# A change to a kernel

A Trainium2 kernel in raw Bass. Each change is traced through the code before it is run; then its result is given, and at the end why.

## The inputs

From the reference program:

~~~python
D_MODEL = 1024
BATCH = 1
SEQ = 512
DEPTH = 1
GRID_W = 64
MEM_LEN = 256
HEAD_DIM = 64
NA_HEADS = 8
NA_WIDTH = NA_HEADS * HEAD_DIM
CONV_WIDTH = D_MODEL - NA_WIDTH
MIX_WIDTH = NA_WIDTH + CONV_WIDTH
CONV_K = 3
NA_WIN_ROWS = 8
NA_WIN_COLS = 16
MEM_HEADS = 4
MEM_HEAD_DIM = 128
MEM_WIDTH = MEM_HEADS * MEM_HEAD_DIM
N_EXPERTS = 16
EC_CAPACITY_FACTOR = 2
EXPERT_FF = 2048
LN_EPS = 1e-5
DN_ALPHA = (2 * DEPTH) ** 0.25
DN_BETA = (8 * DEPTH) ** -0.25
kernel_name = "hybrid_na2d_shortconv_memxattn_ecmoe"
_drawn_inputs = setup_inputs
def setup_inputs(seed: int = 0) -> dict:
    key = jax.random.key(seed)
    ks = jax.random.split(key, 20)
    nrm = lambda k, shape, scale: jax.random.normal(k, shape, jnp.float32) * scale
    L = DEPTH
    return {
        "x": nrm(ks[0], (BATCH, SEQ, D_MODEL), 1.0),
        "mem": nrm(ks[1], (BATCH, MEM_LEN, D_MODEL), 1.0),
        "w_in": nrm(ks[2], (L, D_MODEL, 3 * NA_WIDTH + 3 * CONV_WIDTH), D_MODEL ** -0.5),
        "na_rpb": nrm(ks[3], (L, NA_HEADS, 2 * NA_WIN_ROWS - 1, 2 * NA_WIN_COLS - 1), 0.1),
        "conv_w": nrm(ks[4], (L, CONV_K, CONV_WIDTH), CONV_K ** -0.5),
        "w_mix_out": nrm(ks[5], (L, MIX_WIDTH, D_MODEL), MIX_WIDTH ** -0.5 * DN_BETA),
        "ln1_g": 1.0 + nrm(ks[6], (L, D_MODEL), 0.02),
        "ln1_b": nrm(ks[7], (L, D_MODEL), 0.02),
        "w_mem_q": nrm(ks[8], (L, D_MODEL, MEM_WIDTH), D_MODEL ** -0.5),
        "w_mem_k": nrm(ks[9], (L, D_MODEL, MEM_WIDTH), D_MODEL ** -0.5),
        "w_mem_v": nrm(ks[10], (L, D_MODEL, MEM_WIDTH), D_MODEL ** -0.5),
        "w_mem_out": nrm(ks[11], (L, MEM_WIDTH, D_MODEL), MEM_WIDTH ** -0.5 * DN_BETA),
        "ln2_g": 1.0 + nrm(ks[12], (L, D_MODEL), 0.02),
        "ln2_b": nrm(ks[13], (L, D_MODEL), 0.02),
        "w_router": nrm(ks[14], (L, D_MODEL, N_EXPERTS), D_MODEL ** -0.5),
        "w_exp_gate": nrm(ks[15], (L, N_EXPERTS, D_MODEL, EXPERT_FF), D_MODEL ** -0.5),
        "w_exp_up": nrm(ks[16], (L, N_EXPERTS, D_MODEL, EXPERT_FF), D_MODEL ** -0.5),
        "w_exp_down": nrm(ks[17], (L, N_EXPERTS, EXPERT_FF, D_MODEL), EXPERT_FF ** -0.5 * DN_BETA),
        "ln3_g": 1.0 + nrm(ks[18], (L, D_MODEL), 0.02),
        "ln3_b": nrm(ks[19], (L, D_MODEL), 0.02),
    }
def setup_inputs(seed=0):
    import zlib
    import numpy as np
    out = dict(_drawn_inputs(seed))
    spreads = {}
    factors = {'na_rpb': 8.0,
     'ln1_b': 2.804,
     'ln3_g': 24.741,
     'ln3_b': 24.153,
     'ln2_g': 2.678,
     'ln2_b': 3.719}
    for name, (base, spread) in spreads.items():
        noise = np.random.default_rng([zlib.crc32(name.encode()), seed]).standard_normal(out[name].shape)
        drawn = base * np.exp(spread * noise) if base else spread * noise
        out[name] = __import__('jax').numpy.asarray(drawn.astype(out[name].dtype))
    for name, factor in factors.items():
        out[name] = (out[name] * factor).astype(out[name].dtype)
    return out
~~~

## The kernel

This version passes the check below. Parts that the changes do not touch are left out, as marked.

~~~python
from contextlib import ExitStack
import concourse.bass as bass
import numpy as np
from concourse import mybir
F32 = mybir.dt.float32
F32R = mybir.dt.float32r
ALU = mybir.AluOpType
ACT = mybir.ActivationFunctionType
AX = mybir.AxisListType.X
P = 128
D, S, M = 1024, 512, 256
KT, TT, MT = D // P, S // P, M // P
# ... lines 13 to 19 stand in the diff
ALPHA = float(2 ** 0.25)
EPS = 1e-5
FMIN = float(np.finfo(np.float32).min)
SLOT = 4096
SLOTS = 8
FIRST = 3
EXTRA = 8
# ... lines 27 to 37 stand in the diff
    c[:, C_ID:C_ID + P] = i[:, None] == i[None, :]
# ... lines 39 to 66 stand in the diff
OUT_SLOT = ((1, 2), (4, 5))
MQ_GROUPS = 4
# ... lines 69 to 75 stand in the diff
            return ctx.enter_context(nc.sbuf_tensor(name, [P, *shape], F32))
        def sem(name):
            return ctx.enter_context(nc.semaphore(name))
        ring = sb("ring", SLOTS * SLOT)
        res = sb("res", TT, D)
        xT = sb("xT", KT, S)
        yt = sb("yt", SLOT)
        work = sb("work", 6 * 512)
        kv = sb("kv", 2048)
        ln = sb("ln", 2, D)
        cst = sb("cst", C_N)
        cw = sb("cw", 3, 4)
        wr = sb("wr", KT, E)
        stat = sb("stat", 96)
        def parts(name, tensor, at, *shape):
            return nc.alloc_sbuf_tensor_at(name, [P, *shape], F32R, offset=nc.lookup_mloc(tensor).addr + 4 * at)
        x_hi = parts("x_hi", xT, 0, KT, S)
        x_lo = parts("x_lo", ring, 3 * SLOT, KT, S)
        piece = parts("piece", ring, 2 * SLOT, 2, 2, KT, P)
        y_hi = parts("y_hi", yt, 0, KT, S)
        y_lo = parts("y_lo", ring, 6 * SLOT, KT, S)
        out_w = [[parts(f"out_w{n}{a}", ring, OUT_SLOT[n][a] * SLOT, 2, 4, 512) for a in range(2)] for n in range(2)]
        mq_w = [parts("mq_hi", ring, 7 * SLOT, KT, 512), parts("mq_lo", ring, 0, KT, 512)]
        o_hi = parts("o_hi", yt, 2048, MH, S)
# ... lines 100 to 112 stand in the diff
        pr = [work[:, 1024 + 512 * b:1536 + 512 * b].rearrange("p (j n) -> p j n", j=2) for b in range(2)]
        prT = [work[:, 2048 + 512 * b:2560 + 512 * b].rearrange("p (j n) -> p j n", j=4) for b in range(2)]
        kmT = kv[:, 0:1024].rearrange("p (h m) -> p h m", h=MH)
        vm = kv[:, 1024:2048].rearrange("p (a n) -> p a n", a=MT)
        ident = cst[:, C_ID:C_ID + P]
# ... lines 118 to 130 left out
        afft, chosen, top8 = work[0:E, 0:512], work[0:E, 512:1024], work[0:E, 1024:1032]
        nmax = [stat[:, 2 * b:2 * b + 2] for b in range(2)]
        ssum = [stat[:, 4 + 2 * b:6 + 2 * b] for b in range(2)]
# ... lines 134 to 145 left out
        junk = work[:, 0:D]
        lmax = stat[:, 32:36]
        lsum = stat[:, 36:40]
        lrec = stat[:, 40:44]
# ... lines 150 to 164 stand in the diff
        mo_hi_split, mo_lo_split, mem_hi = sem("mo_hi_split"), sem("mo_lo_split"), sem("mem_hi")
        att_hi, conv_gated, conv_hi, x1_hi = (sem(n) for n in ("att_hi", "conv_gated", "conv_hi", "x1_hi"))
        exp_in = [sem(f"exp_in{s}") for s in range(SLOTS)]
        extra_in = [sem(f"extra_in{n}") for n in range(EXTRAS)]
        half_in, y_started = sem("half_in"), sem("y_started")
        exp_used = sem("exp_used")
        turned = sem("turned")
        turn_kept = [sem(f"turn_kept{b}") for b in range(2)]
# ... lines 173 to 182 stand in the diff
        logits_done, lmaxed, lexped, aff_ready, chosen_ready, ranked = (
            sem(n) for n in ("logits_done", "lmaxed", "lexped", "aff_ready", "chosen_ready", "ranked"))
        half_picked, picked, mixed, mix_kept = (sem(n) for n in ("half_picked", "picked", "mixed", "mix_kept"))
# ... lines 186 to 200 stand in the diff
            n, k = g // 4, OUT_K[g % 4]
            raw = pre_chunk(CH_OUT + n)[:, k:k + 2, :]
# ... lines 203 to 209 stand in the diff
            if first and j == EXTRA:
                return xT[:, :, :].rearrange("p k t -> p (k t)").rearrange("p (k n) -> p k n", k=4)
            s = exp_slot(j, first)
            return ring[:, s * SLOT:(s + 1) * SLOT].rearrange("p (k n) -> p k n", k=4)
# ... lines 214 to 222 left out
        def exp_src(pair, j):
            e, n = 2 * pair + j // CPE, j % CPE
            if n < 8:
                g, w, k = n // 4, (wg_v, wu_v)[n % 2], 4 * (n % 4 // 2)
# ... lines 227 to 241 stand in the diff
                    for h, semaphore in enumerate((half_in, landed)):
                        sp.dma_start(exp_chunk(j, first)[:, 2 * h:2 * h + 2], exp_src(pair, j)[:, 2 * h:2 * h + 2])\
# ... lines 244 to 254 stand in the diff
            load_pre(CH_MK)
            sp.wait_ge(lo_split, 8)
            load_pre(CH_MV)
            sp.wait_ge(lo_split, 12)
            load_pre(5)
            sp.wait_ge(projected, PJ_MV)
            load_pre(6)
            sp.wait_ge(projected, PJ_C)
            load_pre(7)
# ... lines 264 to 269 stand in the diff
            load_pre(CH_MO)
            sp.wait_ge(mq_lo_split, MQ_GROUPS)
            load_exp(0)
            load_exp(1)
            sp.wait_ge(mo_lo_split, MO_GROUPS)
            load_exp(2)
            sp.wait_ge(projected, PJ_MO)
            for m in range(3, 6):
                load_exp(m)
            sp.wait_ge(projected, PJ_MO + 8)
# ... lines 280 to 301 left out
        def _(pool):
# ... lines 303 to 323 left out
            for n in range(3 * TT):
# ... lines 325 to 333 left out
                for g in range(2 * n, min(2 * n + 2, MQ_GROUPS)):
                    k = slice(2 * g, 2 * g + 2)
                    pool.wait_ge(mq_hi_split, g + 1)
                    nc.gpsimd.tensor_tensor(mq_w[1][:, k, :], pre_chunk(CH_MQ)[:, k, :], mq_w[0][:, k, :].bitcast(F32),
                                            ALU.subtract).then_inc(mq_lo_split, 1)
                if n == TT - 1:
                    for h in range(MO_GROUPS):
                        pool.wait_ge(mo_hi_split, h + 1)
                        nc.gpsimd.tensor_tensor(mo_w[1][:, h, :], pre_chunk(CH_MO)[:, h, :],
                                                mo_w[0][:, h, :].bitcast(F32), ALU.subtract).then_inc(mo_lo_split, 1)
        @block.scalar
        def _(act):
            def load_ln(g, b):
# ... lines 347 to 375 stand in the diff
                nc.scalar.activation(dst, pt[n % 2][:, :].rearrange("p (a b) -> p a b", a=4), ACT.Copy)\
                    .then_inc(turn_kept[n % 2], 1)
# ... lines 378 to 426 stand in the diff
            for u in range(NU):
                act.wait_ge(maxed, u + 1)
                if u >= 2:
# ... lines 430 to 436 stand in the diff
                    if n < PJ_MV:
                        keep_proj(n, kmT[:, n - PJ_MK, :], M)
                    elif n < PJ_C:
                        keep_proj(n, vm[:, n - PJ_MV, :])
                    elif n < PJ_H:
                        keep_proj(n, uT[:, n - PJ_C, :])
                    elif n >= PJ_B:
                        act.wait_ge(conv_gated, n - PJ_B + 1)
                        nc.scalar.activation(y_hi[:, 4 + n - PJ_B, :], pj[n % 2][:, :], ACT.Copy).then_inc(conv_hi, 1)
# ... lines 446 to 548 left out
        def _(pe):
            def turn(n, blocks):
                if n >= 2:
                    pe.wait_ge(turn_kept[n % 2], n // 2)
                for a, (src, rows, cols) in enumerate(blocks):
                    mm = nc.tensor.transpose(pt[n % 2][0:cols, a * P:a * P + rows], src, ident[0:rows, 0:rows])
                mm.then_inc(turned, 1)
            def project(n, k, lhs, rhs, width=512):
                if n >= 2:
                    pe.wait_ge(proj_kept[n % 2], n // 2)
                for c in range(k):
                    mm = nc.tensor.matmul(pj[n % 2][:, 0:width], lhs(c), rhs(c), start=c == 0, stop=c == k - 1)
                mm.then_inc(projected, 1)
            def from_x(p):
                n = PIECE_PJ[p]
                hi, lo = piece[:, p % 2, 0], piece[:, p % 2, 1]
                if n >= 2:
# ... lines 566 to 573 stand in the diff
                    mm = nc.tensor.matmul(pj[n % 2][:, :], lo[:, k, :], x_hi[:, k, :], start=False, stop=k == KT - 1)
                mm.then_inc(projected, 1)
# ... lines 576 to 611 stand in the diff
                    t = n - PJ_MV
                    if t == 0:
                        chunk_in(pe, CH_MV)
                    project(n, KT, lambda k: memT[:, k, P * t:P * t + P], lambda k: pre_chunk(CH_MV)[:, k, :])
            def na_scores(u):
                hp, g = divmod(u, 4)
                if u == 0:
# ... lines 619 to 637 stand in the diff
                    for a in range(2):
                        v = vp[:, (g + a) % 4, NAD * (2 * hp + j):NAD * (2 * hp + j) + NAD]
                        mm = nc.tensor.matmul(pv[hp % 2][64 * j:64 * j + 64, P * g:P * g + P], v,
                                              prT[u % 2][:, 2 * j + a, :], start=a == 0, stop=a == 1)
                mm.then_inc(pv_done, 1)
            def turn_probs(n, b, ready):
                pe.wait_ge(probs_ready, ready)
                turn(n, [(pr[b][:, j, P * a:P * a + P], P, P) for j in range(2) for a in range(2)])
            for u in range(NU):
# ... lines 647 to 652 stand in the diff
            na_pv(NU - 1)
            def mix_out(t):
                for c in range(2):
                    n = PJ_OUT + 2 * t + c
                    pe.wait_ge(proj_kept[n % 2], n // 2)
# ... lines 658 to 704 left out
            def mem_scores(v):
                t, hp = divmod(v, 2)
                n = PJ_MQ + 4 * (t // 2) + 3
# ... lines 708 to 714 stand in the diff
                    h = 2 * hp + j
                    mm = nc.tensor.matmul(ps[v % 2][:, M * j:M * j + M], cq[:, h, P * t:P * t + P], kmT[:, h, :],
                                          start=True, stop=True)
                mm.then_inc(scored, 1)
            def mem_pv(v):
                t, hp = divmod(v, 2)
                n = TN_MP + v
                pe.wait_ge(turn_kept[n % 2], n // 2 + 1)
                pe.wait_ge(att_kept[v % 2], 2 + v // 2)
                for j in range(2):
                    for a in range(2):
                        mm = nc.tensor.matmul(pv[v % 2][:, P * j:P * j + P], vm[:, a, P * (2 * hp + j):P * (2 * hp + j) + P],
# ... lines 727 to 795 left out
            def pair(i, first):
# ... lines 797 to 848 left out
                for c in range(2 * TT):
# ... lines 850 to 853 left out
                    mm = nc.tensor.matmul(pv[(c + 1) % 2][:, :], scat[:, t, :], ye[:, 512 * n:512 * n + 512],
# ... lines 855 to 860 left out
        def _(dve):
            links = [0]
            def link(ins):
                links[0] += 1
                ins.then_inc(vec, 1)
                dve.wait_ge(vec, links[0])
            def keep_turn(n, dst):
# ... lines 868 to 892 stand in the diff
                link(nc.vector.reciprocal(rsum[b], ssum[b]))
                for j in range(2):
                    last = nc.vector.tensor_scalar(pr[b][:, j, :], pr[b][:, j, :], rsum[b][:, j:j + 1], None, ALU.mult)
                last.then_inc(probs_ready, 1)
# ... lines 897 to 929 stand in the diff
                        m = n - PJ_H
                        dve.wait_ge(projected, n + 1)
                        dve.wait_ge(proj_kept[(PJ_C + m) % 2], (PJ_C + m) // 2 + 1)
                        nc.vector.tensor_tensor(uT[:, m, :], pj[n % 2][:, :], uT[:, m, :], ALU.mult)\
                            .then_inc(proj_kept[n % 2], 1)
                    elif n >= PJ_B:
                        dve.wait_ge(projected, n + 1)
# ... lines 937 to 965 left out
            def add_half(first, t, a):
# ... lines 967 to 969 left out
                nc.vector.scalar_tensor_tensor(r, r, ALPHA, pj[n % 2][:, :], ALU.mult, ALU.add)\
                    .then_inc(proj_kept[n % 2], 1)
                dve.wait_ge(proj_kept[n % 2], n // 2 + 1)
                link(nc.vector.bn_stats(bn[:, a, :], r))
            def x1_low(t):
                for a in range(2):
                    n = TN_X1 + 2 * t + a
                    dve.wait_ge(x1_hi, 2 * t + a + 1)
                    nc.vector.tensor_tensor(y_lo[:, 4 * a:4 * a + 4, P * t:P * t + P],
# ... lines 979 to 984 stand in the diff
                norm(res, t, t)
                if t:
                    x1_low(t - 1)
            x1_low(TT - 1)
            def mem_max(v):
                b = v % 2
                dve.wait_ge(scored, NU + v + 1)
                dve.wait_ge(exped, 2 * (NU + v - 1))
                link(nc.vector.tensor_reduce(nmax[b], ps[b][:, :].rearrange("p (j n) -> p j n", j=2), AX, ALU.max, negate=True))
                nc.vector.tensor_scalar(nmax[b], nmax[b], float(P) ** -0.5, None, ALU.mult).then_inc(maxed, 1)
            mem_max(0)
            mem_max(1)
            def mem_low(v):
                t, hp = divmod(v, 2)
# ... lines 999 to 1029 left out
            nc.vector.tensor_tensor(aff, lg, per_tile(lmax), ALU.subtract).then_inc(lmaxed, 1)
            dve.wait_ge(lexped, 1)
            link(nc.vector.tensor_reduce(lsum, aff, AX, ALU.add))
            link(nc.vector.reciprocal(lrec, lsum))
            nc.vector.tensor_tensor(aff, aff, per_tile(lrec), ALU.mult).then_inc(aff_ready, 1)
            dve.wait_ge(aff_ready, 1)
# ... lines 1036 to 1047 stand in the diff
            dve.wait_ge(ranked, 1)
            dve.wait_ge(turn_kept[TN_MASK % 2], TN_MASK // 2 + 1)
            link(nc.vector.tensor_tensor(rank.rearrange("p i t e -> p t i e"),
# ... lines 1051 to 1083 left out
            for t in range(TT):
                row, n = y_acc[:, t, :], 2 * TT + t
                if t >= STAT_TILES:
                    for a in range(2):
                        last = nc.vector.bn_stats(bn[:, a, :], y_acc[:, t, 512 * a:512 * a + 512])
# ... lines 1089 to 1095 left out
                else:
                    dve.wait_ge(summed, 3 * t + 3)
                    dve.wait_ge(ln_in, 32 * 3)
                    nc.vector.scalar_tensor_tensor(row, row, minus_mean(t), ln[:, 0, :], ALU.add, ALU.mult)\
                        .then_inc(gained, 1)
                if t >= SCALED_TILES:
# ... lines 1102 to 1118 stand in the diff
    arrays["shape_consts"] = shape_constants()
    args.append(nc.dram_tensor("shape_consts", [P, C_N], F32, kind="ExternalInput").ap())
# ... lines 1121 to 1124 stand in the diff
~~~

## The check

Each version is built for the chip and then run in the instruction-level simulator with its race detector on. The run must end, and the outputs must be finite and agree with the reference within bounds. A version can fail by a data race, a semaphore race, a deadlock, NaN or inf, wrong values, a read of memory that it has not written, or a refusal by the build. The simulator fills memory that was never written with NaN and refuses most reads of bytes that still belong to an earlier tile.

## Change 1, to the kernel above

~~~diff
--- before.py
+++ after.py
@@ -13,7 +13,6 @@
 GRID_W, ROWS = 64, S // 64
 NAH, NAD = 8, 64
 WIN_C = 16
-RPB_R, RPB_C = 15, 31
 MH = 4
 E, CAP, FF = 16, 64, 2048
 PAIRS = E // 2
@@ -27,11 +26,8 @@
 EXTRAS = 2
 CPE = 12
 CPP = 2 * CPE
-RPB_N = NAH * RPB_R * RPB_C
-RPB_PAD = 8
-BSEG = 256
-C_ID, C_TRI, C_ONE, C_RANK, C_MASK = 0, 128, 256, 384, 448
-C_N = C_MASK + 3 * 2 * 16
+C_ID, C_TRI, C_ONE, C_RANK = 0, 128, 256, 384
+C_N = C_RANK + CAP
 def shape_constants():
     c = np.zeros((P, C_N), np.float32)
     i = np.arange(P)
@@ -39,28 +35,19 @@
     c[:, C_TRI:C_TRI + P] = i[:, None] <= i[None, :]
     c[:, C_ONE:C_ONE + P] = 1
     c[:, C_RANK:C_RANK + CAP] = np.arange(1, CAP + 1)
-    x = np.arange(16)
-    cols = [np.where(x < 8, x, 48 + x)] + [16 * n - 8 + x for n in (1, 2, 3)]
-    for kind, g in enumerate((0, 1, 3)):
-        col = 16 * g + i % 16
-        start = np.clip(col - WIN_C // 2, 0, GRID_W - WIN_C)
-        for a in range(2):
-            key = cols[(g + a) % 4]
-            ok = (key[None, :] >= start[:, None]) & (key[None, :] < start[:, None] + WIN_C)
-            c[:, C_MASK + (2 * kind + a) * 16:][:, :16] = np.where(ok, 0, FMIN)
     return c
 KIND = (0, 1, 1, 2)
-BIAS_AT = ((8, 16), (0, 16), (0, 8))
-PJ_MK, PJ_MV, PJ_C, PJ_H, PJ_B, PJ_OUT, PJ_MQ, PJ_MO = 12, 16, 18, 22, 26, 30, 38, 46
-TN_MEM, TN_V, TN_NA, TN_X1, TN_MP, TN_X2, TN_AFF, TN_MASK = 0, 4, 8, 24, 32, 40, 48, 49
+PJ_MK, PJ_MV, PJ_C, PJ_H, PJ_B, PJ_OUT, PJ_MQ, PJ_MO = 8, 12, 14, 18, 22, 26, 34, 42
+TN_NA, TN_X1, TN_MP, TN_X2, TN_AFF, TN_MASK = 0, 16, 24, 32, 40, 41
 NU = 16
 MU = 8
-FILL = [[12, 13], [14, 15], [16], [17]] + [[n] for n in range(PJ_C, PJ_OUT)]
+FILL = [[PJ_MK, PJ_MK + 1], [PJ_MK + 2, PJ_MK + 3], [PJ_MV], [PJ_MV + 1]] + [[n] for n in range(PJ_C, PJ_OUT)]
 CH_MK, CH_MV, CH_OUT, CH_MQ, CH_MO = 3, 4, 8, 10, 11
 PRE_SLOT = (0, 1, 7, 0, 1, 7, 0, 1, 7, 0, 3, 5)
 PIECES = 24
 PIECE_CHUNK = [c for c in (0, 1, 2, 5, 6, 7) for _ in range(4)]
-PIECE_PJ = list(range(12)) + list(range(PJ_C, PJ_OUT))
+V_PIECES = range(8, 12)
+PIECE_PJ = list(range(8)) + [None for _ in V_PIECES] + list(range(PJ_C, PJ_OUT))
 OUT_K = (4, 6, 0, 2)
 OUT_ORDER = [(k + 4) % KT for k in range(KT)]
 POOL_GROUPS, DVE_GROUPS = (0, 1, 4, 5), (2, 3, 6, 7)
@@ -69,7 +56,7 @@
 MO_GROUPS = MH
 STAT_TILES, SCALED_TILES = 3, 2
 MIX = 3 + 8
-def build(nc, x, mem, w_in, na_rpb, conv_w, w_mix_out, ln1_g, ln1_b, w_mem_q, w_mem_k, w_mem_v, w_mem_out,
+def build(nc, x, x_turned, mem_turned, dense, na_bias, conv_w, ln1_g, ln1_b,
           ln2_g, ln2_b, w_router, w_gate, w_up, w_down, ln3_g, ln3_b, consts, out):
     with ExitStack() as ctx:
         def sb(name, *shape):
@@ -100,13 +87,16 @@
         o_lo = parts("o_lo", xT, 0, MH, S)
         mo_w = [parts("mo_hi", ring, SLOT, MH, D), parts("mo_lo", ring, 2 * SLOT, MH, D)]
         na = ring[:, 4 * SLOT:]
-        qz = na[:, 0:4096].rearrange("p (h t) -> p h t", h=NAH)
+        qT = na[:, 0:2048].rearrange("p (h t) -> p h t", h=4)
         kT = na[:, 4096:6144].rearrange("p (h t) -> p h t", h=4)
         vp = na[:, 6144:8192].rearrange("p (a n) -> p a n", a=4)
         memT = na[:, 8192:10240].rearrange("p (k m) -> p k m", k=KT)
         uT = na[:, 10240:12288].rearrange("p (m t) -> p m t", m=4)
-        mem_tok = yt[:, 0:2048].rearrange("p (t d) -> p t d", t=MT)
-        rpb_win = ln[:, :, :].rearrange("p a d -> p (a d)").rearrange("p (h n) -> p h n", h=NAH)
+        x_raw = na[:, 4096:8192].rearrange("p (k t) -> p k t", k=KT)
+        bias_room = [res[:, :, :].rearrange("p t d -> p (t d)"), ln[:, :, :].rearrange("p a d -> p (a d)")]
+        bias = [bias_room[0][:, 2048 * n:2048 * n + 2048].rearrange("p (h n) -> p h n", h=NAH) for n in range(2)]
+        bias.append(bias_room[1].rearrange("p (h n) -> p h n", h=NAH))
+        edge_x = [parts(f"edge_x{n}", yt, 1024 * n, KT, P) for n in range(2)]
         taps_out = yt[:, 2048:4096].rearrange("p (m t) -> p m t", m=4)
         cq = yt[:, 0:2048].rearrange("p (h t) -> p h t", h=MH)
         sc = [work[:, 512 * b:512 * b + 512].rearrange("p (j n) -> p j n", j=2) for b in range(2)]
@@ -150,15 +140,16 @@
         bank = [ctx.enter_context(nc.psum_tensor(f"bank{n}", [P, 512], F32)) for n in range(8)]
         pj, ps, pt, pv = bank[0:2], bank[2:4], bank[4:6], bank[6:8]
         px = pt + pv
-        rpb_pad = nc.dram_tensor("rpb_pad", [RPB_N + 2 * RPB_PAD], F32, kind="Internal").ap()
-        x_in = [sem(f"x_in{t}") for t in range(TT)]
+        x_in = [sem(f"x_in{a}") for a in range(4)]
+        res_in = sem("res_in")
         q_in = [sem(f"q_in{m}") for m in range(4)]
-        ident_in, mem_in, cst_in, small_in = (sem(n) for n in ("ident_in", "mem_in", "cst_in", "small_in"))
+        mem_in, cst_in, small_in = (sem(n) for n in ("mem_in", "cst_in", "small_in"))
         half_set = sem("half_set")
-        rpb_padded, rpb_in = sem("rpb_padded"), sem("rpb_in")
         ln_in = sem("ln_in")
         pre_in = {s: sem(f"pre_in{s}") for s in sorted(set(PRE_SLOT))}
-        x_turned, x_hi_kept, x_lo_kept = (sem(n) for n in ("x_turned", "x_hi_kept", "x_lo_kept"))
+        x_hi_kept, x_lo_kept = sem("x_hi_kept"), sem("x_lo_kept")
+        edge_hi_kept, edge_lo_kept, bias_in = sem("edge_hi_kept"), sem("edge_lo_kept"), sem("bias_in")
+        v_used, v_kept_act, v_kept_dve = sem("v_used"), sem("v_kept_act"), sem("v_kept_dve")
         hi_split, lo_split = sem("hi_split"), sem("lo_split")
         out_hi, out_lo_pool, out_lo_dve = sem("out_hi"), sem("out_lo_pool"), sem("out_lo_dve")
         mq_hi_split, mq_lo_split = sem("mq_hi_split"), sem("mq_lo_split")
@@ -173,10 +164,9 @@
         projected = sem("projected")
         proj_kept = [sem(f"proj_kept{b}") for b in range(2)]
         scored = sem("scored")
-        scores_kept = [sem(f"scores_kept{b}") for b in range(2)]
         pv_done = sem("pv_done")
         att_kept = [sem(f"att_kept{b}") for b in range(2)]
-        zeroed, maxed, exped, probs_ready = (sem(n) for n in ("zeroed", "maxed", "exped", "probs_ready"))
+        maxed, exped, probs_ready = (sem(n) for n in ("maxed", "exped", "probs_ready"))
         var_ready, gained, rstd_ready, normed, scaled, shifted, summed = (
             sem(n) for n in ("var_ready", "gained", "rstd_ready", "normed", "scaled", "shifted", "summed"))
         vec = sem("vec")
@@ -186,15 +176,10 @@
         silu_done, hid_ready, hid_turned, hidT_kept, ye_kept = (
             sem(n) for n in ("silu_done", "hid_ready", "hid_turned", "hidT_kept", "ye_kept"))
         stored = sem("stored")
-        def cols512(w, n):
-            return w.rearrange("(k p) n -> p k n", p=P)[:, :, 512 * n:512 * n + 512]
-        win, wmo = w_in[0], w_mix_out[0]
-        pre_src = [cols512(win, 0), cols512(win, 1), cols512(win, 2), cols512(w_mem_k[0], 0), cols512(w_mem_v[0], 0),
-                   cols512(win, 4), cols512(win, 5), cols512(win, 3), cols512(wmo, 0), cols512(wmo, 1),
-                   cols512(w_mem_q[0], 0), w_mem_out[0].rearrange("(k p) n -> p k n", p=P)]
+        def pre_flat(c):
+            return ring[:, PRE_SLOT[c] * SLOT:(PRE_SLOT[c] + 1) * SLOT]
         def pre_chunk(c):
-            s = ring[:, PRE_SLOT[c] * SLOT:(PRE_SLOT[c] + 1) * SLOT]
-            return s.rearrange("p (k n) -> p k n", k=4 if c == CH_MO else KT)
+            return pre_flat(c).rearrange("p (k n) -> p k n", k=4 if c == CH_MO else KT)
         def chunk_in(eng, c):
             eng.wait_ge(pre_in[PRE_SLOT[c]], 16 * PRE_SLOT[1:c + 1].count(PRE_SLOT[c]))
         def out_group(g):
@@ -203,7 +188,13 @@
             w = out_w[n][0 if k >= 4 else 1]
             return raw, w[:, 0, k % 4:k % 4 + 2, :], w[:, 1, k % 4:k % 4 + 2, :]
         def raw_piece(p):
-            return pre_chunk(PIECE_CHUNK[p])[:, :, P * (p % 4):P * (p % 4) + P]
+            flat = pre_flat(PIECE_CHUNK[p])[:, 1024 * (p % 4):1024 * (p % 4) + 1024]
+            return flat.rearrange("p (k n) -> p k n", k=KT)
+        def piece_used(eng, p):
+            if p in V_PIECES:
+                eng.wait_ge(v_used, p - V_PIECES[0] + 1)
+            else:
+                eng.wait_ge(projected, PIECE_PJ[p] + 1)
         def exp_slot(j, first):
             return (j + FIRST - (0 if first and j < EXTRA else EXTRAS)) % SLOTS
         def exp_chunk(j, first):
@@ -227,15 +218,19 @@
                 return w[bass.ds(e, 1), :, k:k + 4, 1024 * g:1024 * g + 1024].rearrange("e p k f -> (e p) k f")
             k = 4 * (n - 8)
             return wd_v[bass.ds(e, 1), :, k:k + 4, :].rearrange("e p k d -> (e p) k d")
+        def edge_tokens(v):
+            return v.rearrange("p k (s t) -> p k s t", s=8)[:, :, 0:8:7, :]
         def key_tokens(v, a):
             if a == 0:
-                return v.rearrange("p (r g c) -> p r g c", r=ROWS, g=8)[:, :, 0:8:7, :]
-            return v.rearrange("p (r c) -> p r c", r=ROWS)[:, :, 16 * a - 8:16 * a + 8]
+                return v.rearrange("p (s t) -> p s t", s=8)[:, 0:8:7, :]
+            return v[:, P * a - 64:P * a + 64]
+        def key_x(part, k, a):
+            return (x_hi, x_lo)[part][:, k, P * a - 64:P * a + 64] if a else edge_x[part][:, k, :]
         block = ctx.enter_context(nc.Block())
         @block.sync
         def _(sp):
             def load_pre(c):
-                sp.dma_start(pre_chunk(c), pre_src[c]).then_inc(pre_in[PRE_SLOT[c]], 16)
+                sp.dma_start(pre_flat(c), dense[c]).then_inc(pre_in[PRE_SLOT[c]], 16)
             def load_exp(j, pair=0, first=True):
                 landed = extra_in[0] if first and j == EXTRA else exp_in[exp_slot(j, first)]
                 if j == CPP - 1:
@@ -244,11 +239,17 @@
                             .then_inc(semaphore, 16)
                     return
                 sp.dma_start(exp_chunk(j, first), exp_src(pair, j)).then_inc(landed, 16)
-            sp.dma_start(cst[:, 0:C_TRI], consts[:, 0:C_TRI]).then_inc(ident_in, 16)
-            for t in range(TT):
-                sp.dma_start(res[:, t, :], x[0, P * t:P * t + P, :]).then_inc(x_in[t], 16)
-            for m in range(4):
-                sp.dma_start(raw_piece(m), pre_src[0][:, :, P * m:P * m + P]).then_inc(q_in[m], 16)
+            def load_x(a):
+                sp.dma_start(x_raw[:, 2 * a:2 * a + 2, :], x_turned[:, 2 * a:2 * a + 2, :]).then_inc(x_in[a], 16)
+            def load_q(m):
+                sp.dma_start(raw_piece(m), dense[0, :, 1024 * m:1024 * m + 1024].rearrange("p (k n) -> p k n", k=KT))\
+                    .then_inc(q_in[m], 16)
+            load_x(0)
+            load_q(0)
+            for a in range(1, 4):
+                load_x(a)
+            for m in range(1, 4):
+                load_q(m)
             load_pre(1)
             load_pre(2)
             sp.wait_ge(lo_split, 4)
@@ -264,6 +265,8 @@
             for c, done in ((CH_OUT, 16), (CH_OUT + 1, 20)):
                 sp.wait_ge(lo_split, done)
                 load_pre(c)
+            sp.wait_ge(maxed, NU - 1)
+            sp.dma_start(res[:], x.rearrange("(t p) d -> p t d", p=P)).then_inc(res_in, 16)
             sp.wait_ge(projected, PJ_OUT)
             load_pre(CH_MQ)
             sp.wait_ge(projected, PJ_MQ)
@@ -347,29 +350,21 @@
                 act.dma_start(ln[:, 0, :], g.to_broadcast([P, D])).then_inc(ln_in, 16)
                 act.dma_start(ln[:, 1, :], b.to_broadcast([P, D])).then_inc(ln_in, 16)
             def load_small():
-                act.dma_start(mem_tok, mem[0].rearrange("(t p) d -> p t d", p=P)).then_inc(mem_in, 16)
-                act.dma_start(cst[:, C_TRI:], consts[:, C_TRI:]).then_inc(cst_in, 16)
-                flat = na_rpb[0].rearrange("h r c -> (h r c)")
-                act.dma_start(rpb_pad[RPB_PAD:RPB_PAD + RPB_N], flat).then_inc(rpb_padded, 16)
-                act.dma_start(rpb_pad[0:RPB_PAD], flat[0:RPB_PAD]).then_inc(rpb_padded, 16)
-                act.dma_start(rpb_pad[RPB_PAD + RPB_N:], flat[0:RPB_PAD]).then_inc(rpb_padded, 16)
+                act.dma_start(memT, mem_turned).then_inc(mem_in, 16)
+                act.dma_start(cst[:], consts).then_inc(cst_in, 16)
+                act.dma_start(bias_room[0], na_bias[:, 0:4096]).then_inc(bias_in, 16)
+                act.dma_start(bias_room[1], na_bias[:, 4096:6144]).then_inc(bias_in, 16)
                 with nc.allow_non_contiguous_dma(reason="a few per-channel scalars"):
                     for k in range(3):
                         act.dma_start(cw[:, k, :], conv_w[0, k].rearrange("(m p) -> p m", p=P)).then_inc(small_in, 16)
                 act.dma_start(wr[:], w_router[0].rearrange("(k p) e -> p k e", p=P)).then_inc(small_in, 16)
-            seg = (ROWS - 1) * RPB_C + 32
-            def load_bias():
-                act.wait_ge(rpb_padded, 48)
-                for r in range(ROWS):
-                    src = bass.AP(rpb_pad.tensor, RPB_C * r, [[1, 16], [RPB_R * RPB_C, NAH], [1, seg]])
-                    act.dma_start(rpb_win[16 * r:16 * r + 16, :, 0:seg], src).then_inc(rpb_in, 16)
             def split(p):
                 if p < 4:
                     act.wait_ge(q_in[p], 16)
                 else:
                     chunk_in(act, PIECE_CHUNK[p])
                 if p >= 2:
-                    act.wait_ge(projected, PIECE_PJ[p - 2] + 1)
+                    piece_used(act, p - 2)
                 nc.scalar.activation(piece[:, p % 2, 0, :, :], raw_piece(p), ACT.Copy).then_inc(hi_split, 1)
             def keep_turn(n, dst):
                 act.wait_ge(turned, n + 1)
@@ -378,49 +373,34 @@
             def keep_proj(n, dst, width=512):
                 act.wait_ge(projected, n + 1)
                 nc.scalar.activation(dst, pj[n % 2][:, 0:width], ACT.Copy).then_inc(proj_kept[n % 2], 1)
-            for n in range(2 * TT):
-                t, a = divmod(n, 2)
-                act.wait_ge(x_turned, n + 1)
-                nc.scalar.activation(x_hi[:, 4 * a:4 * a + 4, P * t:P * t + P],
-                                     px[n % 4][:, :].rearrange("p (a b) -> p a b", a=4), ACT.Copy).then_inc(x_hi_kept, 1)
+            def split_x(a):
+                k = slice(2 * a, 2 * a + 2)
+                act.wait_ge(x_in[a], 16)
+                nc.scalar.activation(x_hi[:, k, :], x_raw[:, k, :], ACT.Copy).then_inc(x_hi_kept, 1)
+            split_x(0)
             split(0)
+            for a in range(1, 4):
+                split_x(a)
             split(1)
+            nc.scalar.activation(edge_x[0].rearrange("p k (s t) -> p k s t", s=2), edge_tokens(x_raw), ACT.Copy)                .then_inc(edge_hi_kept, 1)
             load_small()
             for n in range(4):
                 split(n + 2)
-                if n == 0:
-                    act.wait_ge(zeroed, 1)
                 act.wait_ge(projected, n + 1)
-                for j in range(2):
-                    h = slice(64 * j, 64 * j + 64)
-                    last = nc.scalar.activation(qz[h, 2 * n + j, :].rearrange("p (g r c) -> p g r c", g=4, r=ROWS),
-                                                pj[n % 2][h, :].rearrange("p (r g c) -> p g r c", r=ROWS, g=4),
-                                                ACT.Copy, scale=NAD ** -0.5)
-                last.then_inc(proj_kept[n % 2], 1)
-            load_bias()
+                nc.scalar.activation(qT[:, n, :], pj[n % 2][:, :], ACT.Copy, scale=NAD ** -0.5)\
+                    .then_inc(proj_kept[n % 2], 1)
+            act.wait_ge(edge_lo_kept, 1)
             for n in range(4, 8):
                 split(n + 2)
                 keep_proj(n, kT[:, n - 4, :])
-            for t in range(MT):
-                keep_turn(TN_MEM + 2 * t, memT[:, 0:4, P * t:P * t + P])
-            for m in range(4):
-                n = 8 + m
-                if m < 2:
-                    split(n + 2)
-                act.wait_ge(projected, n + 1)
-                src = pj[n % 2]
-                nc.scalar.activation(uT[:, m, 0:P].rearrange("p (r g c) -> p r g c", r=ROWS, g=2),
-                                     key_tokens(src[:, :], 0), ACT.Copy)
-                nc.scalar.activation(uT[:, m, P:S].rearrange("p (a r x) -> p a r x", a=3, r=ROWS),
-                                     src[:, :].rearrange("p (r c) -> p r c", r=ROWS)[:, :, 8:56]
-                                     .rearrange("p r (a x) -> p a r x", a=3), ACT.Copy).then_inc(proj_kept[n % 2], 1)
-            for m in range(4):
-                keep_turn(TN_V + m, vp[:, :, P * m:P * m + P])
+            split(10)
+            split(11)
+            act.wait_ge(v_used, 4)
+            for a in range(2):
+                nc.scalar.activation(vp[:, a, :], px[a][:, :], ACT.Copy).then_inc(v_kept_act, 1)
             def keep_att(hp):
                 act.wait_ge(pv_done, 4 * hp + 4)
-                nc.scalar.activation(y_hi[:, hp, :].rearrange("p (r g c) -> p g r c", r=ROWS, g=4),
-                                     pv[hp % 2][:, :].rearrange("p (g r c) -> p g r c", g=4, r=ROWS), ACT.Copy)\
-                    .then_inc(att_hi, 1)
+                nc.scalar.activation(y_hi[:, hp, :], pv[hp % 2][:, :], ACT.Copy).then_inc(att_hi, 1)
             def split_out(g):
                 raw, hi, _ = out_group(g)
                 nc.scalar.activation(hi, raw, ACT.Copy).then_inc(out_hi, 1)
@@ -430,7 +410,7 @@
                     act.wait_ge(turned, TN_NA + u - 1)
                 for j in range(2):
                     nc.scalar.activation(pr[u % 2][:, j, :], sc[u % 2][:, j, :], ACT.Exp, bias=nmax[u % 2][:, j:j + 1],
-                                         accum_out=ssum[u % 2][:, j:j + 1]).then_inc(exped, 1)
+                                         scale=-1.0, accum_out=ssum[u % 2][:, j:j + 1]).then_inc(exped, 1)
                 if 4 <= u < NU - 2:
                     split(10 + u)
                 for n in FILL[u]:
@@ -566,8 +546,12 @@
                     pe.wait_ge(proj_kept[n % 2], n // 2)
                 pe.wait_ge(hi_split, p + 1)
                 for k in range(KT):
+                    if p == 0 and k % 2 == 0:
+                        pe.wait_ge(x_hi_kept, k // 2 + 1)
                     nc.tensor.matmul(pj[n % 2][:, :], hi[:, k, :], x_hi[:, k, :], start=k == 0, stop=False)
                 for k in range(KT):
+                    if p == 0 and k % 2 == 0:
+                        pe.wait_ge(x_lo_kept, k // 2 + 1)
                     nc.tensor.matmul(pj[n % 2][:, :], hi[:, k, :], x_lo[:, k, :], start=False, stop=False)
                 pe.wait_ge(lo_split, p + 1)
                 for k in range(KT):
@@ -576,36 +560,35 @@
             def turns_kept(n):
                 for b in range(2):
                     pe.wait_ge(turn_kept[b], n // 2 + 1)
-            pe.wait_ge(ident_in, 16)
-            for t in range(TT):
-                pe.wait_ge(x_in[t], 16)
-                for a in range(2):
-                    n = 2 * t + a
-                    if n >= 4:
-                        pe.wait_ge(x_lo_kept, n - 3)
-                    for k in range(4):
-                        mm = nc.tensor.transpose(px[n % 4][:, P * k:P * k + P],
-                                                 res[:, t, P * (4 * a + k):P * (4 * a + k) + P], ident)
-                    mm.then_inc(x_turned, 1)
-            pe.wait_ge(x_lo_kept, 2 * TT)
+            def v_from_x(p):
+                hi, lo = (piece[:, p % 2, h].rearrange("p k n -> p (k n)").rearrange("p (k n) -> p k n", k=2)
+                          for h in range(2))
+                k0 = 2 * (p - V_PIECES[0])
+                if k0 == 0:
+                    pe.wait_ge(edge_hi_kept, 1)
+                    pe.wait_ge(edge_lo_kept, 1)
+                pe.wait_ge(hi_split, p + 1)
+                for j in range(2):
+                    for a in range(4):
+                        nc.tensor.matmul(px[a][:, :], key_x(0, k0 + j, a), hi[:, j, :], start=k0 + j == 0, stop=False)
+                        nc.tensor.matmul(px[a][:, :], key_x(1, k0 + j, a), hi[:, j, :], start=False, stop=False)
+                pe.wait_ge(lo_split, p + 1)
+                for j in range(2):
+                    for a in range(4):
+                        mm = nc.tensor.matmul(px[a][:, :], key_x(0, k0 + j, a), lo[:, j, :],
+                                              start=False, stop=k0 + j == KT - 1)
+                mm.then_inc(v_used, 1)
             for p in range(8):
                 from_x(p)
-            pe.wait_ge(mem_in, 16)
-            for t in range(MT):
-                for a in range(2):
-                    turn(TN_MEM + 2 * t + a, [(mem_tok[:, t, P * k:P * k + P], P, P) for k in range(4 * a, 4 * a + 4)])
-            for p in range(8, 12):
-                from_x(p)
-            for m in range(4):
-                pe.wait_ge(proj_kept[m % 2], (8 + m) // 2 + 1)
-                turn(TN_V + m, [(uT[:, m, P * a:P * a + P], P, P) for a in range(4)])
+            for p in V_PIECES:
+                v_from_x(p)
             def filler(n):
                 if n >= PJ_C:
                     from_x(12 + n - PJ_C)
                 elif n < PJ_MV:
                     m = n - PJ_MK
                     if m == 0:
-                        turns_kept(TN_MEM + 3)
+                        pe.wait_ge(mem_in, 16)
                         chunk_in(pe, CH_MK)
                     project(n, KT, lambda k: pre_chunk(CH_MK)[:, k, P * m:P * m + P], lambda k: memT[:, k, :], M)
                 else:
@@ -619,19 +602,18 @@
                     for b in range(2):
                         pe.wait_ge(proj_kept[b], 4)
                 if u >= 2:
-                    pe.wait_ge(scores_kept[u % 2], u // 2)
-                for j in range(2):
-                    q = qz[:, 2 * hp + j, P * g:P * g + P]
-                    for a in range(2):
-                        mm = nc.tensor.matmul(ps[u % 2][:, M * j + P * a:M * j + P * a + P], q,
-                                              key_tokens(kT[:, hp, :], (g + a) % 4), start=True, stop=True)
+                    pe.wait_ge(maxed, u - 1)
+                for a in range(2):
+                    for j in range(2):
+                        h = slice(64 * j, 64 * j + 64)
+                        at = M * (u % 2) + P * a
+                        mm = nc.tensor.matmul(ps[j][:, at:at + P], qT[h, hp, P * g:P * g + P],
+                                              key_tokens(kT[h, hp, :], (g + a) % 4), start=True, stop=True)
                 mm.then_inc(scored, 1)
             def na_pv(u):
                 hp, g = divmod(u, 4)
                 n = TN_NA + u
                 pe.wait_ge(turn_kept[n % 2], n // 2 + 1)
-                if u == 0:
-                    turns_kept(TN_V + 3)
                 if g == 0 and hp >= 2:
                     pe.wait_ge(att_kept[hp % 2], hp // 2)
                 for j in range(2):
@@ -647,6 +629,10 @@
                 na_scores(u)
                 for n in FILL[u]:
                     filler(n)
+                if u == 0:
+                    pe.wait_ge(cst_in, 16)
+                    pe.wait_ge(v_kept_act, 2)
+                    pe.wait_ge(v_kept_dve, 2)
                 turn_probs(TN_NA + u, u % 2, u + 1)
                 if u:
                     na_pv(u - 1)
@@ -708,7 +694,7 @@
                 for b in range(2):
                     pe.wait_ge(proj_kept[b], n // 2 + 1)
                 if v < 2:
-                    pe.wait_ge(scores_kept[v % 2], NU // 2)
+                    pe.wait_ge(maxed, NU)
                 else:
                     pe.wait_ge(exped, 2 * (NU + v - 1))
                 for j in range(2):
@@ -868,25 +854,14 @@
                 dve.wait_ge(turned, n + 1)
                 nc.vector.tensor_copy(dst, pt[n % 2][:, :].rearrange("p (a b) -> p a b", a=4))\
                     .then_inc(turn_kept[n % 2], 1)
-            nc.vector.memset(qz, 0.0).then_inc(zeroed, 1)
-            for n in range(2 * TT):
-                t, a = divmod(n, 2)
-                hi = x_hi[:, 4 * a:4 * a + 4, P * t:P * t + P].bitcast(F32)
-                dve.wait_ge(x_hi_kept, n + 1)
-                nc.vector.tensor_tensor(x_lo[:, 4 * a:4 * a + 4, P * t:P * t + P],
-                                        px[n % 4][:, :].rearrange("p (a b) -> p a b", a=4), hi, ALU.subtract)\
+            for a in range(4):
+                k = slice(2 * a, 2 * a + 2)
+                dve.wait_ge(x_hi_kept, a + 1)
+                nc.vector.tensor_tensor(x_lo[:, k, :], x_raw[:, k, :], x_hi[:, k, :].bitcast(F32), ALU.subtract)\
                     .then_inc(x_lo_kept, 1)
-            for t in range(MT):
-                keep_turn(TN_MEM + 2 * t + 1, memT[:, 4:8, P * t:P * t + P])
-            def window(u, a):
-                hp, g = divmod(u, 4)
-                v = rpb_win[:, 2 * hp, (ROWS - 1) * RPB_C + 31 - BIAS_AT[KIND[g]][a]:]
-                return bass.AP(v.tensor, v.offset, [list(v.ap[0]), [BSEG, 2], [-RPB_C, ROWS], [-1, 16]])
-            def col_mask(u, a):
-                v = cst[:, C_MASK + 32 * KIND[u % 4] + 16 * a:]
-                return bass.AP(v.tensor, v.offset, [list(v.ap[0]), [0, 2], [0, ROWS], [1, 16]])
-            def by_chunk(v, a):
-                return v.rearrange("p (j a r x) -> p j a r x", j=2, a=2, r=ROWS)[:, :, a]
+            dve.wait_ge(edge_hi_kept, 1)
+            nc.vector.tensor_tensor(edge_x[1].rearrange("p k (s t) -> p k s t", s=2), edge_tokens(x_raw),
+                                    edge_x[0].rearrange("p k (s t) -> p k s t", s=2).bitcast(F32), ALU.subtract)                .then_inc(edge_lo_kept, 1)
             def normalise(u):
                 b = u % 2
                 dve.wait_ge(exped, 2 * (u + 1))
@@ -897,33 +872,32 @@
             def taps(m):
                 y, u = taps_out[:, m, :], uT[:, m, :]
                 dve.wait_ge(proj_kept[(PJ_H + m) % 2], (PJ_H + m) // 2 + 1)
+                def add(to, of, tap):
+                    return nc.vector.scalar_tensor_tensor(y[:, to], u[:, of], cw[:, tap, m:m + 1], y[:, to], ALU.mult, ALU.add)
                 link(nc.vector.tensor_scalar(y, u, cw[:, 1, m:m + 1], None, ALU.mult))
-                link(nc.vector.scalar_tensor_tensor(y[:, 1:S], u[:, 0:S - 1], cw[:, 0, m:m + 1], y[:, 1:S], ALU.mult, ALU.add))
-                link(nc.vector.scalar_tensor_tensor(y[:, 0:S - 1], u[:, 1:S], cw[:, 2, m:m + 1], y[:, 0:S - 1], ALU.mult, ALU.add))
+                add(slice(1, 8), slice(S - 8, S - 1), 0)
+                link(add(slice(8, S), slice(0, S - 8), 0))
+                add(slice(S - 8, S - 1), slice(1, 8), 2)
+                link(add(slice(0, S - 8), slice(8, S), 2))
             def att_low(hp):
-                def grid(v):
-                    return v.rearrange("p (r g c) -> p g r c", r=ROWS, g=4)
                 dve.wait_ge(att_hi, hp + 1)
-                src = pv[hp % 2][:, :].rearrange("p (g r c) -> p g r c", g=4, r=ROWS)
-                nc.vector.tensor_tensor(grid(y_lo[:, hp, :]), src, grid(y_hi[:, hp, :].bitcast(F32)), ALU.subtract)\
+                nc.vector.tensor_tensor(y_lo[:, hp, :], pv[hp % 2][:, :], y_hi[:, hp, :].bitcast(F32), ALU.subtract)\
                     .then_inc(att_kept[hp % 2], 1)
+            dve.wait_ge(v_used, 4)
+            for a in range(2, 4):
+                nc.vector.tensor_copy(vp[:, a, :], px[a][:, :]).then_inc(v_kept_dve, 1)
             dve.wait_ge(small_in, 64)
-            dve.wait_ge(rpb_in, 16 * ROWS)
-            dve.wait_ge(cst_in, 16)
+            dve.wait_ge(bias_in, 32)
             for u in range(NU):
                 b = u % 2
                 dve.wait_ge(scored, u + 1)
                 if u >= 2:
                     dve.wait_ge(exped, 2 * (u - 1))
-                flat = sc[b].rearrange("p j n -> p (j n)")
-                for a in range(2):
-                    last = nc.vector.tensor_tensor(by_chunk(flat, a), by_chunk(ps[b][:, :], a), window(u, a), ALU.add)
-                last.then_inc(scores_kept[b], 1)
-                dve.wait_ge(scores_kept[b], u // 2 + 1)
-                for a in range(2):
-                    last = nc.vector.tensor_tensor(by_chunk(flat, a), by_chunk(flat, a), col_mask(u, a), ALU.add)
-                link(last)
-                nc.vector.tensor_reduce(nmax[b], sc[b], AX, ALU.max, negate=True).then_inc(maxed, 1)
+                for j in range(2):
+                    last = nc.vector.tensor_tensor_reduce(sc[b][:, j, :], ps[j][:, M * b:M * b + M],
+                                                          bias[KIND[u % 4]][:, 2 * (u // 4) + j, :], -1.0, -FMIN, ALU.add,
+                                                          ALU.min, nmax[b][:, j:j + 1])
+                last.then_inc(maxed, 1)
                 normalise(u)
                 for n in FILL[u]:
                     if PJ_H <= n < PJ_B:
@@ -979,6 +953,7 @@
                                             pt[n % 2][:, :].rearrange("p (a b) -> p a b", a=4),
                                             x_hi[:, 4 * a:4 * a + 4, P * t:P * t + P].bitcast(F32), ALU.subtract)\
                         .then_inc(turn_kept[n % 2], 1)
+            dve.wait_ge(res_in, 16)
             for t in range(TT):
                 for a in range(2):
                     add_half(PJ_OUT, t, a)
@@ -1036,12 +1011,16 @@
             nc.vector.tensor_copy(gate.rearrange("p i t e -> p t i e"), aff.rearrange("p t (i e) -> p t i e", e=2))\
                 .then_inc(mix_kept, 1)
             dve.wait_ge(turned, TN_AFF + 1)
-            nc.vector.tensor_copy(afft, pt[TN_AFF % 2][0:E, :]).then_inc(turn_kept[TN_AFF % 2], 1)
+            def by_token(v):
+                return v.rearrange("p (r c) -> p r c", r=ROWS)
+            def turned_tokens(v):
+                return v.rearrange("p (c r) -> p r c", r=ROWS)
+            nc.vector.tensor_copy(by_token(afft), turned_tokens(pt[TN_AFF % 2][0:E, :])).then_inc(turn_kept[TN_AFF % 2], 1)
             dve.wait_ge(turn_kept[TN_AFF % 2], TN_AFF // 2 + 1)
             for _ in range(CAP // 8):
                 link(nc.vector.max(top8, afft))
                 link(nc.vector.match_replace(afft, top8, afft, -1.0))
-            nc.vector.tensor_scalar(chosen, afft, 0.0, None, ALU.is_lt).then_inc(chosen_ready, 1)
+            nc.vector.tensor_scalar(turned_tokens(chosen), by_token(afft), 0.0, None, ALU.is_lt).then_inc(chosen_ready, 1)
             dve.wait_ge(turned, TN_MASK + 1)
             nc.vector.tensor_copy(mask_tok, pt[TN_MASK % 2][:, :].rearrange("p (t n) -> p t n", t=TT)[:, :, 0:E])\
                 .then_inc(turn_kept[TN_MASK % 2], 1)
@@ -1102,17 +1081,50 @@
                     dve.wait_ge(gained, n + 1)
                     dve.wait_ge(rstd_ready, n + 1)
                     nc.vector.scalar_tensor_tensor(row, row, rstd(t), ln[:, 1, :], ALU.mult, ALU.add).then_inc(normed, 1)
-_INS = ["x", "mem", "w_in", "na_rpb", "conv_w", "w_mix_out", "ln1_g", "ln1_b", "w_mem_q", "w_mem_k", "w_mem_v",
-        "w_mem_out", "ln2_g", "ln2_b", "w_router", "w_exp_gate", "w_exp_up", "w_exp_down", "ln3_g", "ln3_b"]
+_INS = ["x", "x_turned", "mem_turned", "dense", "na_bias", "conv_w", "ln1_g", "ln1_b", "ln2_g", "ln2_b", "w_router", "w_exp_gate", "w_exp_up", "w_exp_down", "ln3_g", "ln3_b"]
+def by_column(x):
+    return x.reshape(ROWS, GRID_W, D).transpose(1, 0, 2).reshape(S, D)
+def bias_table(rpb):
+    i = np.arange(P)
+    x = np.arange(16)
+    cols = [np.where(x < 8, x, 48 + x)] + [16 * n - 8 + x for n in (1, 2, 3)]
+    out = np.empty((P, 3, NAH, 2, 16, ROWS), np.float32)
+    dr = np.arange(ROWS)[None, None, :] - (i % 8)[:, None, None] + ROWS - 1
+    for kind, g in enumerate((0, 1, 3)):
+        col = (16 * g + i // 8)[:, None, None]
+        start = np.clip(col - WIN_C // 2, 0, GRID_W - WIN_C)
+        for a in range(2):
+            key = cols[(g + a) % 4][None, :, None]
+            dc = np.clip(key - col, 1 - WIN_C, WIN_C - 1) + WIN_C - 1
+            ok = (key >= start) & (key < start + WIN_C)
+            for h in range(NAH):
+                out[:, kind, h, a] = np.where(ok, rpb[h][dr, dc], np.float32(FMIN))
+    return out.reshape(P, 3 * NAH * 2 * 16 * ROWS)
+def by_row(w):
+    return w.reshape(-1, P, w.shape[1]).transpose(1, 0, 2)
+def dense_chunks(w_in, w_out, w_q, w_k, w_v, w_o):
+    def pieces(w):
+        return by_row(w).reshape(P, KT, 4, P).transpose(0, 2, 1, 3)
+    blocks = [w_in[:, 512 * n:512 * n + 512] for n in range(6)]
+    chunks = [pieces(blocks[0]), pieces(blocks[1]), by_row(blocks[2]), by_row(w_k), by_row(w_v), pieces(blocks[4]),
+              pieces(blocks[5]), pieces(blocks[3]), by_row(w_out[:, 0:512]), by_row(w_out[:, 512:1024]), by_row(w_q),
+              by_row(w_o)]
+    return np.stack([c.reshape(P, SLOT) for c in chunks])
 def kernel(**inputs):
     import concourse.bacc as bacc
     from concourse.bass_utils import run_bass_kernel_spmd
     nc = bacc.Bacc("TRN2", target_bir_lowering=False, num_devices=1)
     arrays, args = {}, []
+    laid = {
+        "x": by_column(np.asarray(inputs["x"])[0]),
+        "x_turned": by_row(by_column(np.asarray(inputs["x"])[0]).T),
+        "na_bias": bias_table(np.asarray(inputs["na_rpb"])[0]),
+        "mem_turned": by_row(np.asarray(inputs["mem"])[0].T),
+        "dense": dense_chunks(*(np.asarray(inputs[w])[0] for w in ("w_in", "w_mix_out", "w_mem_q", "w_mem_k",
+                                                                   "w_mem_v", "w_mem_out"))),
+    }
     for name in _INS:
-        a = inputs[name]
-        if name == "na_rpb":
-            a = np.flip(np.asarray(a), (2, 3))
+        a = laid[name] if name in laid else inputs[name]
         a = np.ascontiguousarray(a)
         arrays[f"in_{name}"] = a
         args.append(nc.dram_tensor(f"in_{name}", a.shape, F32, kind="ExternalInput").ap())
@@ -1121,4 +1133,4 @@
     args.append(nc.dram_tensor("out_0", [1, S, D], F32, kind="ExternalOutput").ap())
     build(nc, *args)
     r = run_bass_kernel_spmd(nc, [arrays], core_ids=[0])
-    return r.results[0]["out_0"]
+    return r.results[0]["out_0"].reshape(1, GRID_W, ROWS, D).transpose(0, 2, 1, 3).reshape(1, S, D)
~~~

### Trace

1. Hunks in order.
- Constants: mask columns go, `C_N` = 448. `PJ_*` drops by 4, `TN_*` by 8. `V_PIECES` = 8..11 have no projection number.
- `build` takes host-laid `x_turned`, `mem_turned`, `dense`, `na_bias`.
- Views: `qT` (slot 4), `x_raw` (all of slot 5), `bias` in `res` and `ln`, `edge_x` in `yt`.
- Semaphores: `zeroed`, `scores_kept`, `ident_in`, `rpb_*` go; `res_in`, `bias_in`, `edge_*`, `v_*` arrive.
- sync: flat loads, late `res` load.
- scalar: `split_x`, edge copy, `qT`, two V copies, Exp with `scale=-1.0`.
- tensor: `v_from_x` into `px`, scores in `ps[j]`, new waits.
- vector: `x_lo`, edge low part, two V copies, column-order taps, `tensor_tensor_reduce`, token reorder around top-k.
- Host: column-major tokens, final transpose.

2. Numbering. Removed turns: 4 for mem, 4 for V, so 8; removed projections: 4. Both are even, so bank parity holds. `FILL` runs MK 8..11, MV 12..13, then 14..25 at u=4..15. `PIECE_PJ[12]` = 14 = `PJ_C`, which matches `from_x(12 + n - PJ_C)`. The wait `proj_kept[b], 4` at u=0 covers exactly q and k, numbers 0..7.

3. Startup. Can `kT` overwrite `x_raw` too early? `x_raw` is na 4096:8192; `kT` is its first half and `vp` its second. Readers are `split_x`, the `x_lo` subtract and both edge parts. ACT does `act.wait_ge(edge_lo_kept, 1)` before the first `kT` write, and that vector op follows the four `x_lo` ops on a strict FIFO queue; PE also waited `x_lo_kept` up to 4 before `projected` could reach 1. `vp` is written after `v_used` 4, and PE waited both edge semaphores before that. Ordered.

4. Is there a start-up cycle? ACT runs split_x(0), split(0), split_x(1..3), split(1), edge copy, loads, then split(2), which needs `projected` 1. PE from_x(0) needs `x_hi_kept`, `x_lo_kept`, `hi_split` 1 and `lo_split` 1, none of which needs later ACT work. At n=4, edge low needs only the earlier edge copy. split(10) needs `v_used` 1, which needs piece 8, split at n=6. split(11) needs `v_used` 2, from piece 9, split at n=7. ACT then waits `v_used` 4, from pieces 10 and 11. No cycle appears. The Pool lines making the low part are left out.

5. V product. Chunk 2 is laid by `by_row`, so flat piece p%4 holds k = 2(p%4) and the next, 512 columns each; `v_from_x` views 1024 elements as k=2 by 512. For p=8, k0=0 starts four groups, one per bank of `px`; p=11, k0=6 stops them. Is a bank shared by two groups? Each `px[a]` has one group. Before the first transpose into `pt`, PE waits `v_kept_act` 2 and `v_kept_dve` 2, so neither copy meets a PE write.

6. Edge tokens. Token index is 8c+r; s=0 and s=7 are columns 0..7 and 56..63, matching `cols[0]` on the host. Chunk a is 128a-64..128a+64, columns 16a-8..16a+7. `edge_x` fills yt 0:2048, which attention's `y_hi` overwrites only after ACT waited `v_used` 4.

7. Scores: the most suspicious place. Both parities of u now share `ps[0]` and `ps[1]`, so can PE write half 1 while VectorE reads half 0 of the same bank? The Trainium skill's PSUM page says such a pair collides by bank and quadrant even at different addresses, and `pe.wait_ge(maxed, u - 1)` alone would allow it. On PE, however, `na_scores(u)` follows `turn_probs(..., u)` of the preceding trip, which waits `probs_ready` >= u; that increment comes from `normalise(u-1)`, issued after u-1's scores were read and after waiting `exped`, which needs `maxed`. For u=1 the wait is `probs_ready` 1; for u=15 it is 15. The `maxed` wait is weaker than what already holds, and the collision is closed.

8. Row tiles. `qT[h, ...]` contracts 64 rows from partition 0 or 64. The PSUM page says different row tiles must not write one bank together. Here j=0 goes to `ps[0]` and j=1 to `ps[1]`, so each bank sees one row tile in this phase. `mem_scores` later waits `maxed` 16.

9. Softmax. `tensor_tensor_reduce` takes one PSUM and one SBUF input, [128,256] each. With scale -1 and a min started at `-FMIN`, the stored value is -(s+b) and `nmax` is -max. Exp with `scale=-1.0` gives exp(s+b-max). Masked cells hold about +3.4e38 in `sc`, finite, and give 0. Reuse of `sc[b]` and `nmax[b]` waits `exped` 2(u-1), all of u-2. The argument order is assumed; the Trainium skill does not say it.

10. Bias values. Kind sizes are 8*2*16*8 = 2048. Row index is key row - i%8 + 7. The old flipped window gives column 7+x+B-i; for kind 1, a=0, B=0 the new one is (x-8-i)+15, equal. The clip touches only disallowed cells.

11. Can the `res` load destroy bias? `res` holds kinds 0 and 1, last read at u=14; SP waits `maxed` 15. u=15 uses kind 2, in `ln`. VectorE waits `res_in` 16 before `add_half`. SP's stall there follows `CH_OUT+1`, and `maxed` 15 needs only chunks 0..7. No deadlock. The `load_ln` call sites are left out; the former kernel read `ln` at every u as well.

12. Taps. The previous sequence token is index-8, and column 0 takes 504+r-1: y[1:8] from u[504:511], correct. The next mirrors it. The unlinked short add precedes a linked one on FIFO VectorE, so later overlapping reads come after it.

13. Removed waits. `cst_in` leaves VectorE, but PE waits it before the first transpose, and VectorE's later uses follow `turned`. `small_in` totals 64 and `bias_in` 32. MK waits `mem_in` directly. The old qz zeroing is unneeded with 64-row operands.

14. Routing and output. `afft` is put into row-major order and `chosen` back into column order, each with matching [16,8,64] views. Residual rows are column-major, and the final reshape and transpose undo that.

15. No printed line yields a fault. The riskiest new access is the shared score banks, closed by the `probs_ready` wait in `turn_probs`. Residual doubt lies in left-out Pool lines and the reduce's operand convention. The forecast is a pass.

Verdict before the run: it passes the check (chance of passing: 82 in 100).

### Result

The version passed the check. It also gave the right result on a Trainium2 chip.

## Why change 1 passed

A near version failed with a data race:

~~~text
RaceCondition: Single-core race (core 0)
WRITE(ring) without proper synchronization with prior op READ(ring) which is DVE instruction #5, but this WRITE is only synchronized with DVE instructions through #4.
Prior Instruction I-3381 : DVE TensorTensor wait:S[edge_hi_kept]>=1 out=[dt.float32r@edge_x1_65_set:[[1024, 128], [1, 1024]]] in=[dt.float32@ring_set+20480:[[32768, 128], [512, 8], [448, 2], [1, 64]], dt.float32@edge_x0_64_set:[[1024, 128], [1, 1024]]] op=AluOpType.subtract  update:S[edge_lo_kept]++1
[cut]
~~~

From that version to this one:

~~~diff
--- before.py
+++ after.py
@@ -390,4 +390,5 @@
                 nc.scalar.activation(qT[:, n, :], pj[n % 2][:, :], ACT.Copy, scale=NAD ** -0.5)\
                     .then_inc(proj_kept[n % 2], 1)
+            act.wait_ge(edge_lo_kept, 1)
             for n in range(4, 8):
                 split(n + 2)
~~~

The easiest place to break is the overlay in ring slot 5. `x_raw` is `na[:, 4096:8192]`, and `kT` is `na[:, 4096:6144]`, its first half. VectorE's fifth instruction, the low edge part, still reads `edge_tokens(x_raw)` while ACT is about to write `kT`. `act.wait_ge(edge_lo_kept, 1)`, placed before `keep_proj(n, kT[:, n - 4, :])`, orders that read before the write.

The near version lacks only this line. Its message names a WRITE(ring) and the prior read, I-3381, at `ring_set+20480`. As 5 × 4096 = 20480, this is the start of `x_raw`. The writer is not named; likely it is the first `keep_proj` into `kT`. "Only synchronized with DVE instructions through #4" fits: PE waits `x_lo_kept` up to 4 in `from_x(0)`, so ACT's wait on `projected` covers the four `x_lo` subtracts, not the fifth. PE waits for `edge_lo_kept` only in `v_from_x`, too late for `kT`.

The deciding rule comes from the message and the code: a semaphore chain covers only the instructions up to the increment waited for. The skill states that engines synchronise only through semaphores. The race on the chip was not run.

The trace in hindsight. Step 3 decided it: it asked whether `kT` could overwrite `x_raw` too early and closed it with `act.wait_ge(edge_lo_kept, 1)`, the very line the near version lacks. Step 15 ranked the shared score banks as riskiest; their order by `probs_ready` recounts correctly, u for `na_scores(u)`.

The result settles the doubts on the Pool low-part lines that step 4 left open, and on the operand order of `tensor_tensor_reduce` that step 9 assumed: values were right in the simulator and on the chip. Step 11 rested on left-out `load_ln` call sites, and step 13 partly on left-out later VectorE uses.

To carry over. When a change places a staging buffer under a later result in the same bytes, list every reader of the staged data, late small ones included, and check that the overwriting engine's waits cover the last reader itself, not only an earlier instruction on that engine.
